# A change to a kernel

A Trainium2 kernel in raw Bass. Each change is traced through the code before it is run; then its result is given, and at the end why.

## The inputs

From the reference program:

~~~python
D_MODEL = 1024
BATCH = 1
SEQ = 1024
DEPTH = 1
DEC_BATCH = 8
DEC_SEQ = 8
PAST_LEN = 8192
PAGE_SIZE = 128
D_PLE = 256
A_HEADS = 8
A_HEAD_DIM = 64
A_WIDTH = A_HEADS * A_HEAD_DIM
DECAY_LORA = 64
AAA_LORA = 64
GATE_LORA = 128
GN_EPS_RWKV = 64e-5
B_HEADS = 4
B_QK_DIM = 64
B_V_DIM = 128
B_QK_WIDTH = B_HEADS * B_QK_DIM
B_WIDTH = B_HEADS * B_V_DIM
RET_CHUNK = 128
ROPE_BASE = 10000.0
GN_EPS = 1e-5
MIX_WIDTH = A_WIDTH + B_WIDTH
SHIFT_WIDTH = 3 * A_WIDTH + DECAY_LORA + AAA_LORA + GATE_LORA
IN_WIDTH = SHIFT_WIDTH + 2 * B_QK_WIDTH + 2 * B_WIDTH
N_GROUPS = 4
EXPERTS_PER_GROUP = 4
N_EXPERTS = N_GROUPS * EXPERTS_PER_GROUP
D_EXPERT = 256
TOP_K_INNER = 2
DEEPNORM_ALPHA = (2 * DEPTH) ** 0.25
DEEPNORM_BETA = (8 * DEPTH) ** -0.25
LN_EPS = 1e-5
kernel_name = "hybrid_rwkv7_retention_hmoe_step"
~~~

The reference program's inputs, by name, type and shape:

~~~text
x_prompt: float32 [1, 1024, 1024]
x_sample: float32 [8, 8, 1024]
p_prompt: float32 [1, 1, 1024, 256]
p_sample: float32 [1, 8, 8, 256]
state_wkv: float32 [1, 8, 8, 64, 64]
state_shift: float32 [1, 8, 1024]
state_ret: float32 [1, 8, 4, 64, 128]
w_in: float32 [1, 1024, 3328]
mu_shift: float32 [1, 1792]
w_decay_up: float32 [1, 64, 512]
decay_base: float32 [1, 512]
w_aaa_up: float32 [1, 64, 512]
aaa_base: float32 [1, 512]
w_gate_up: float32 [1, 128, 512]
k_k: float32 [1, 512]
k_a: float32 [1, 512]
r_k: float32 [1, 8, 64]
lnx_g: float32 [1, 8, 64]
lnx_b: float32 [1, 8, 64]
ret_gn_g: float32 [1, 4, 128]
ret_gn_b: float32 [1, 4, 128]
w_out: float32 [1, 1024, 1024]
ln1_g: float32 [1, 1024]
ln1_b: float32 [1, 1024]
router_coarse_w: float32 [1, 1024, 4]
router_coarse_b: float32 [1, 4]
router_fine_w: float32 [1, 1024, 16]
router_fine_b: float32 [1, 16]
expert_w1: float32 [1, 16, 1024, 256]
expert_w3: float32 [1, 16, 1024, 256]
expert_w2: float32 [1, 16, 256, 1024]
ln2_g: float32 [1, 1024]
ln2_b: float32 [1, 1024]
w_ple: float32 [1, 256, 1024]
w_ple_gate: float32 [1, 1024, 1024]
ple_norm_g: float32 [1, 1024]
~~~

## The kernel

This version passes the check below. Parts that the changes do not touch are left out, as marked.

~~~python
from contextlib import ExitStack
import numpy as np
import concourse.bass as bass
from concourse import mybir
F32 = mybir.dt.float32
F16 = mybir.dt.float16
U32 = mybir.dt.uint32
I32 = mybir.dt.int32
ALU = mybir.AluOpType
ACT = mybir.ActivationFunctionType
AX = mybir.AxisListType.X
P = 128
D = 1024
KD = D // P
# ... lines 15 to 18 left out
HA, NA = 8, 64
WA = HA * NA
HB, NK, NV = 4, 64, 128
SHIFT_W = 3 * WA + 64 + 64 + 128
# ... lines 23 to 30 left out
NT = SEQ // P
# ... lines 32 to 40 left out
LEVELS = 7
# ... lines 42 to 56 left out
VEC = ["decay_base", "aaa_base", "k_k", "k_a", "r_k", "lnx_g", "lnx_b", "ret_gn_g", "ret_gn_b"]
VEC_OFF = dict(zip(VEC, range(0, WA * 9, WA)))
VEC_N = WA * 9
# ... lines 60 to 141 left out
        self.sem = ctx.enter_context(nc.semaphore(name)) if ctx is not None else nc.alloc_semaphore(name)
# ... lines 143 to 146 left out
    def at(self, t, j=None):
        return (t * self.per + (self.per if j is None else j) + (1 if self.primed else 0)) * self.by
# ... lines 149 to 152 left out
def project(nc, soft, arena, x_all, w_mixed, w_plain, mu, proj, wx, ws, load_next):
# ... lines 154 to 156 left out
    kp = KD // pieces
    half = NSLICE // 4
    assert per % nb == 0 and nb % 2 == 0 and TILES // 2 >= pieces and NSLICE == 8 and MIXED == 4
    with ExitStack() as ctx:
# ... lines 161 to 194 left out
        with nc.Block() as block:
# ... lines 196 to 232 left out
            def _(pe):
                def two_slices(i, mixed):
                    width, s0 = wide[mixed], 0 if mixed else MIXED
                    for q in range(per):
# ... lines 237 to 246 left out
                        for k in range(KD):
                            if m == 0 and k % kp == 0:
                                pe.wait_ge(w_lo, (s0 + 2 * i + u) * pieces + k // kp + 1)
# ... lines 250 to 282 left out
            def _(act):
# ... lines 284 to 286 left out
                def split_w(s, c):
                    u, r, mixed = s % 2, slice(kp * c, kp * c + kp), s < MIXED
# ... lines 289 to 316 left out
            def _(dve):
# ... lines 318 to 320 left out
                def split_w(s, c):
                    dve.wait_ge(w_hi, s * pieces + c + 1)
                    u, r, mixed = s % 2, slice(kp * c, kp * c + kp), s < MIXED
# ... lines 324 to 354 left out
class Arena:
    PARTS = (("sh", SHIFT_W), ("curB", IN_W - SHIFT_W), ("fc", FC_N), ("bt", WA), ("kt", WA), ("gate", WA), ("kh", HB * NK),
             ("wlo", WA), ("wga", WA), ("mc", MC_N), ("mtu", HA * HALF), ("rest", HALF + P // 8))
    def __init__(self, nc, ctx):
        self.all = ctx.enter_context(nc.sbuf_tensor("arena", [P, sum(w for _, w in self.PARTS)], F32))
        at = 0
# ... lines 361 to 386 left out
def mixer(nc, const, arena, proj, fconst, s0T_d, r0_d, yT_d, wkv_p, ret_p, wkv_s, ret_s, w_out, wo_in, wx, ws, sorted_h):
    signals = []
    with ExitStack() as ctx:
# ... lines 390 to 403 left out
        sh = with_arena("sh", SHIFT_W)
        curB = with_arena("curB", IN_W - SHIFT_W)
        loraT = sb("loraT", [P, 2 * P])
        lw = sb("lw", [P, WA])
        ga = sb("ga", [P, WA])
        gate = with_arena("gate", WA)
        kk = sb("kk", [P, WA])
        kp = sb("kp", [P, WA])
        t1 = sb("t1", [P, WA])
        t3 = sb("t3", [P, WA])
        e1 = sb("e1", [P, WA])
        e2 = sb("e2", [P, WA])
        e3 = sb("e3", [P, WA])
# ... lines 417 to 419 left out
        bt = with_arena("bt", WA)
        kt = with_arena("kt", WA)
        bonus = two("bonus", [P, HA])
# ... lines 423 to 435 left out
        L, M, MT, X = ([z[:, 4 * g:4 * g + 4] for g in range(2)] for z in (L_all, M_all, MT_all, X_all))
        MTu = [z.rearrange("p (h t) -> p h t", h=HA) for z in (sb("mtu", [P, HA * HALF]), arena.part["mtu"])]
        spread = sb("spread", [TS, 3, WA])
# ... lines 439 to 441 left out
        S = sb("S", [P, HA // 2, NA])
        S0 = sb("S0", [P, HA // 2, 2, NA])
        R = sb("R", [P, HB // 2, 2, NV])
        t2 = sb("t2", [P, WA])
        y = sb("y", [P, HA + HB * 2, NA])
        sq = sb("sq", [P, WA])
        sg = sb("sg", [P, WA])
# ... lines 449 to 452 left out
        rv_spread = [past[0:TS, 512 * n:512 * n + 512] for n in range(3)] + [z[0:TS] for z in (kk, kp, t3, ga, e3)]
# ... lines 454 to 462 left out
        def v(name, width=WA):
            return vec[:, VEC_OFF[name]:VEC_OFF[name] + width]
        eye_c = mcs[:, MC_EYE:MC_EYE + HALF]
        def heads(x, n):
            return x.rearrange("p (h d) -> p h d", h=n)
# ... lines 468 to 479 left out
        bonus_d = sig("bonus_d", 3)
# ... lines 481 to 554 left out
        def later(t, n):
            return not isinstance(t, int) or t >= n
        @block.sync
        def _(sp):
            def load(t, u, k, sample=False):
                if later(t, 2):
# ... lines 561 to 563 left out
                if sample:
                    rows = proj[SAMPLE0:SAMPLE0 + DB * (DS + 1)].rearrange("(b t) c -> b t c", b=DB)
                    sp.dma_start(sh[u][0:TS, :], rows[:, 1:, 0:SHIFT_W]).then_inc(rwkv_in[u].sem, 16)
                    sp.dma_start(past[0:TS, :], rows[:, :DS, IN_W:]).then_inc(rwkv_in[u].sem, 16)
                    sp.dma_start(curB[u][0:TS, :], rows[:, 1:, SHIFT_W:IN_W]).then_inc(ret_in[u].sem, 16)
                else:
                    own = proj[1:1 + SEQ].rearrange("(n p) c -> n p c", p=P)[t]
                    sp.dma_start(sh[u][:], own[:, 0:SHIFT_W]).then_inc(rwkv_in[u].sem, 16)
# ... lines 572 to 587 left out
            load(NT, 0, NT // 2, sample=True)
# ... lines 589 to 612 left out
        def _(pe):
            mm = nc.tensor.matmul
            def f_loraT(t, u):
                pe.wait_ge(lora_d.sem, lora_d.at(t))
                pe.wait_ge(exp_a.sem, exp_a.at(t, 0))
                if later(t, 1):
                    pe.wait_ge(sc_d.sem, sc_d.at(t - 1))
                    pe.wait_ge(loff_a.sem, loff_a.at(t - 1))
                if later(t, 2):
                    pe.wait_ge(yT_a.sem, yT_a.at(t - 3))
                nc.tensor.transpose(B[0][:, 0:P], sh[u][:, 3 * WA:3 * WA + P], ident[:])
                nc.tensor.transpose(B[0][:, P:2 * P], sh[u][:, 3 * WA + P:3 * WA + 2 * P], ident[:]).then_inc(loraT_p.sem, 1)
# ... lines 625 to 641 left out
            def turn(t, u):
                srcs = [(e2, scaled_d, 4), (bt[u], scaled_d, 1), (e1, scaled_d, 3), (kt[u], scaled_d, 2)]
                for n, (src, s, j) in enumerate(srcs):
                    pe.wait_ge(s.sem, s.at(t, j))
                    if n >= 2:
                        pe.wait_ge(turn_a.sem, turn_a.at(t, n - 1))
                    for q in range(4):
                        m = nc.tensor.transpose(B[2 + n % 2][:, q * P:(q + 1) * P], src[:, q * P:(q + 1) * P], ident[:])
                    m.then_inc(turn_p.sem, 1)
                    if n == 2:
                        lower(t)
                pe.wait_ge(rot_d.sem, rot_d.at(t))
                pe.wait_ge(turn_a.sem, turn_a.at(t, 3))
                for q in range(4):
                    src = rot[:, q * P:(q + 1) * P] if q < 2 else qh[:, (q - 2) * P:(q - 1) * P]
                    m = nc.tensor.transpose(B[2][:, q * P:(q + 1) * P], src, ident[:])
                m.then_inc(turn_p.sem, 1)
                pe.wait_ge(turn_a.sem, turn_a.at(t, 4))
                for q in range(2):
                    m = nc.tensor.transpose(B[3][:, q * P:(q + 1) * P], rot[:, (q + 2) * P:(q + 3) * P], ident[:])
                m.then_inc(turn_p.sem, 1)
            def lower(t):
                pe.wait_ge(turn_a.sem, turn_a.at(t, 2))
                pe.wait_ge(exp_a.sem, exp_a.at(t))
                if later(t, 2):
# ... lines 667 to 673 left out
                if later(t, 1):
# ... lines 675 to 689 left out
            def grams(t, q):
# ... lines 691 to 693 left out
                elif q == 1:
                    pe.wait_ge(state_d.sem, state_d.at(t, 0))
                    if later(t, 1):
# ... lines 697 to 714 left out
            def level(t, j, last=LEVELS - 1, between=None):
                n = 2 * (j - 1)
                for g in range(2):
                    if j == 1:
                        pe.wait_ge(l_a.sem, l_a.at(t, g + 1))
                        pe.wait_ge(m0_d.sem, m0_d.at(t, g + 1))
                        pe.wait_ge(turn_a.sem, turn_a.at(t, 6))
                    else:
                        pe.wait_ge(m_d.sem, m_d.at(t, n - 2 + g + 1))
                    nc.tensor.nop(nofuse=True)
                    for h in range(4):
                        for c in (lo, hi):
                            m = mm(B[2 + g][c, h * HALF:(h + 1) * HALF], L[g][c, h], M[g][c, h], start=True, stop=True)
                    m.then_inc(x_p.sem, 1)
                if j == 1:
                    grams(t, 2)
                    pe.wait_ge(gram_d.sem, gram_d.at(t, 4))
                if between is not None:
                    between()
                for g in range(2):
                    pe.wait_ge(x_a.sem, x_a.at(t, n + g + 1))
                    if j == 1:
                        pe.wait_ge(m0_d.sem, m0_d.at(t, 2 + g + 1))
                    else:
                        pe.wait_ge(mt_d.sem, mt_d.at(t, n - 2 + g + 1))
                    nc.tensor.nop(nofuse=True)
                    if j < last:
                        for h in range(4):
                            for c in (lo, hi):
                                m = mm(B[4 + g][c, h * HALF:(h + 1) * HALF], MT[g][c, h], X[g][c, h], start=True, stop=True)
                        m.then_inc(m_p.sem, 1)
                    for h in range(4):
                        for c in (lo, hi):
                            m = mm(B[6 + g][c, h * HALF:(h + 1) * HALF], X[g][c, h], MT[g][c, h], start=True, stop=True)
                    m.then_inc(mt_p.sem, 1)
                    if j == 1 and g == 0:
                        grams(t, 3)
                if j == 1:
                    scores(t)
# ... lines 754 to 768 left out
            def chunk(t, u, i, sample, last):
                n = TS if sample else P
                vA, vB = sh[u], curB[u]
                pe.wait_ge(mt_d.sem, mt_d.at(t, 2 * last if sample else None))
                if not sample:
                    pe.wait_ge(state_d.sem, state_d.at(t, 0))
                for h in range(HB):
                    q, r = h // 2, slice(64 * (h % 2), 64 * (h % 2) + 64)
                    o = B[6][0:n, h * NV:(h + 1) * NV]
                    if sample:
# ... lines 779 to 781 left out
                    m = mm(o, scT[0:n, h, 0:n], vB[0:n, 512 + h * NV:512 + (h + 1) * NV], start=False, stop=sample or h % 2 == 1)
                m.then_inc(o_p.sem, 1)
                if not sample:
# ... lines 785 to 789 left out
                pe.wait_ge(x_a.sem, x_a.at(t, 2 * last if sample else None))
                value = [vA[0:n, 2 * WA + h * NA:2 * WA + (h + 1) * NA] for h in range(HA)]
                cols = [slice(h * NA, (h + 1) * NA) for h in range(HA)]
                if sample:
# ... lines 794 to 803 left out
                if later(t, 1):
                    turn_y(t - 1, 0)
                pe.wait_ge(w_a.sem, w_a.at(t))
                if not sample:
                    pe.wait_ge(mtu_g.sem, mtu_g.at(t))
                for h in range(HA):
                    if sample:
# ... lines 811 to 815 left out
                if later(t, 1):
                    turn_y(t - 1, 1)
                if sample:
                    token_sums(vblk_d, vnew_p, kt[u], rv_spread, (0, 1))
                pe.wait_ge(u_a.sem, u_a.at(t))
                pe.wait_ge(m_d.sem, m_d.at(t, 2 * last - 2 if sample else None))
                if not sample:
# ... lines 823 to 827 left out
                if sample:
# ... lines 829 to 878 left out
            def turn_y(t, n):
                s, b = ((yb_d, 1), (ya_d, 0))[n]
                if n == 0:
                    pe.wait_ge(exp_a.sem, exp_a.at(NT if later(t, NT - 1) and isinstance(t, int) else t + 2))
# ... lines 883 to 896 left out
            def body(t, u, i):
                turn(t, u)
                grams(t, 0)
                grams(t, 1)
                level(t, 1)
                level(t, 2, between=lambda: lower_off(t))
                level(t, 3)
                level(t, 4, between=lambda: f_loraT(t + 1, 1 - u))
                f_z(t + 1, 1 - u)
                level(t, 5)
# ... lines 907 to 911 left out
            def end():
                turn(NT, 0)
# ... lines 914 to 916 left out
                level(NT, 1, LEVELS_S - 1)
                ret_sums(0)
                ret_sums(1)
                level(NT, 2, LEVELS_S - 1)
# ... lines 921 to 927 left out
        def _(act):
            fn = nc.scalar.activation
            cp = nc.scalar.copy
            def f_lora(t, u):
                act.wait_ge(mix_d.sem, mix_d.at(t))
                w, g = sh[u][:, 3 * WA:3 * WA + 64], sh[u][:, 3 * WA + P:3 * WA + 2 * P]
# ... lines 934 to 946 left out
            def f_gate(t, u):
                act.wait_ge(z_p.sem, z_p.at(t, 3))
                if later(t, 2):
# ... lines 950 to 960 left out
            def turn(t):
                outs = [(arT[:, :, 0], 2, 512), (bT[:], 3, 512), (arT[:, :, 1], 2, 512), (kT[:], 3, 512), (qT[:], 2, 512), (kTr[:], 3, 256)]
                for n, (out, b, w) in enumerate(outs):
                    act.wait_ge(turn_p.sem, turn_p.at(t, n + 1))
                    cp(out, B[b][:, 0:w].rearrange("p (q t) -> p q t", t=P)).then_inc(turn_a.sem, 1)
                    if n == 2:
                        act.wait_ge(l_p.sem, l_p.at(t))
                        for g in range(2):
                            cp(L[g][:], B[g][:, 0:4 * HALF].rearrange("p (h t) -> p h t", t=HALF)).then_inc(l_a.sem, 1)
            def level(t, j, between=None):
                for g in range(2):
                    n = 2 * (j - 1) + g + 1
                    if g == 1 and between is not None:
                        between()
                    act.wait_ge(x_p.sem, x_p.at(t, n))
                    if j > 1:
                        act.wait_ge(mt_p.sem, mt_p.at(t, n - 2))
                    cp(X[g][:], B[2 + g][:, 0:4 * HALF].rearrange("p (h t) -> p h t", t=HALF)).then_inc(x_a.sem, 1)
# ... lines 979 to 994 left out
            def silu_in(t, u):
                if later(t, 1):
                    act.wait_ge(yb_d.sem, yb_d.at(t - 1))
                fn(sg[:], curB[u][:, 1024:1536], ACT.Tanh, scale=0.5).then_inc(sil_a.sem, 1)
            def tail(t, u, n, sample):
                if not sample:
# ... lines 1001 to 1003 left out
                if sample:
                    silu_in(t, u)
                if later(t, 1):
# ... lines 1007 to 1009 left out
                if later(t, 1):
                    turn_y(t - 1, 1)
                act.wait_ge(yb_d.sem, yb_d.at(t, 3))
                fn(sq[:], y[:, 8:16].rearrange("p h d -> p (h d)"), ACT.Square).then_inc(sq_a.sem, 1)
            def fetch(t, u, m):
                at = (u + m) % 2
                act.dma_start(raw[at], wx[EARLY_CHUNKS + TILE_CHUNKS * t + m]).then_inc(raw_in[at].sem, 16)
            def put(t, u, m):
                act.wait_ge(pair_d.sem, pair_d.at(t, m + 1))
                at = (u + m) % 2
                act.dma_start(ws[EARLY_CHUNKS + TILE_CHUNKS * t + m], pair[at]).then_inc(pair_out[at].sem, 16)
            def has_chunks(t):
                return not (isinstance(t, int) and t == NT - 1)
            def renew(t, u):
                if later(t, 1):
                    put(t - 1, 1 - u, TILE_CHUNKS - 1)
                if has_chunks(t):
                    if later(t, 1):
                        fetch(t, u, 0)
                    fetch(t, u, 1)
            def swap(t, u, m):
                if has_chunks(t):
                    put(t, u, m)
                    if m + 2 < TILE_CHUNKS:
                        fetch(t, u, m + 2)
            def chunk(t, u, i, m):
                if not has_chunks(t):
                    return
                at, earlier = (u + m) % 2, TILE_CHUNKS * i + (TILE_CHUNKS * u + m) // 2
                if later(t, 1) or m >= 2:
                    act.wait_ge(pair_out[at].sem, 16 * earlier)
                act.wait_ge(raw_in[at].sem, 16 * (earlier + 1))
                split_hi(nc.scalar, pair[at][:, 0], raw[at], W_SCALE).then_inc(pair_a.sem, 1)
            def eye(t):
                if later(t, 1):
                    act.wait_ge(x_p.sem, x_p.at(t - 1))
                for g in range(2):
                    cp(M[g][:], eye_c.unsqueeze(1).broadcast_to([P, 4, HALF])).then_inc(eye_a.sem, 1)
            def square_a(t):
                act.wait_ge(ya_d.sem, ya_d.at(t, 3))
                fn(t2[:], y[:, 0:8].rearrange("p h d -> p (h d)"), ACT.Square).then_inc(sq_a.sem, 1)
            def turn_y(t, n):
                if n == 0:
                    act.wait_ge(yT_out.sem, yT_out.at(t, 0))
                act.wait_ge(yT_p.sem, yT_p.at(t, n + 1))
                cp(yT[:, 4 - 4 * n:8 - 4 * n], B[1 - n][:].rearrange("p (k t) -> p k t", t=P)).then_inc(yT_a.sem, 1)
            def start():
                yT_a.prime(act)
                fetch(0, 0, 0)
                const.wait(act)
                eye(0)
                f_lora(0, 0)
                f_kksq(0)
                f_loraT(0)
                f_z(0, 0)
# ... lines 1065 to 1072 stand in the diff
                level(t, 2)
                lower_off(t)
                chunk(t, u, i, 0)
                chunk(t, u, i, 1)
                level(t, 3, lambda: swap(t, u, 0))
                f_lora(t + 1, 1 - u)
                swap(t, u, 1)
                f_kksq(t + 1)
                level(t, 4)
# ... lines 1082 to 1089 stand in the diff
                swap(t, u, 2)
                swap(t, u, 3)
                tail(t, u, P, False)
                eye(t + 1)
                chunk(t, u, i, 4)
            def end():
                turn(NT)
                sample_o()
                square_a(NT - 1)
                sample_w()
                level(NT, 1)
                level(NT, 2)
                tail(NT, 0, TS, True)
                square_a(NT)
                turn_y(NT, 0)
                turn_y(NT, 1)
            tiles(act, start, body, end)
        @block.vector
        def _(dve):
            tt = nc.vector.tensor_tensor
            ts = nc.vector.tensor_scalar
            stt = nc.vector.scalar_tensor_tensor
            def f_mix(t, u, k):
                dve.wait_ge(rwkv_in[u].sem, (k + 1) * 32)
                tt(sh[u][:], sh[u][:], past[:], ALU.add).then_inc(mix_d.sem, 1)
            def f_lora(t, u):
                dve.wait_ge(lora_a.sem, lora_a.at(t))
                g = sh[u][:, 3 * WA + P:3 * WA + 2 * P]
                ts(g, g, 0.5, 0.5, ALU.mult, ALU.add).then_inc(lora_d.sem, 1)
            def f_kk1(t, u):
                dve.wait_ge(mix_d.sem, mix_d.at(t))
                tt(kk[:], sh[u][:, WA:2 * WA], v("k_k"), ALU.mult).then_inc(kk_d.sem, 1)
                dve.wait_ge(kksq_a.sem, kksq_a.at(t))
                nc.vector.tensor_reduce(ss[:], heads(e3[:], HA), AX, ALU.add).then_inc(kk_d.sem, 1)
                dve.wait_ge(kk_d.sem, kk_d.at(t, 2))
                ts(ss[:], ss[:], 1e-24, None, ALU.max).then_inc(kk_d.sem, 1)
            def f_z(t):
                dve.wait_ge(z_p.sem, z_p.at(t, 1))
                tt(lw[:], B[1][:], v("decay_base"), ALU.add).then_inc(z_d.sem, 1)
                dve.wait_ge(z_p.sem, z_p.at(t, 2))
                tt(ga[:], B[0][:], v("aaa_base"), ALU.add).then_inc(z_d.sem, 1)
            def f_lwa(t):
                dve.wait_ge(tz_a.sem, tz_a.at(t, 1))
                ts(lw[:], lw[:], 1.0, W_CONST / 2, ALU.add, ALU.mult).then_inc(lwa_d.sem, 1)
                dve.wait_ge(tz_a.sem, tz_a.at(t, 2))
                ts(ga[:], ga[:], 0.5, 0.5, ALU.mult, ALU.add).then_inc(lwa_d.sem, 1)
            def f_kk2(t, u):
                dve.wait_ge(rn_g.sem, rn_g.at(t))
                tt(heads(kk[:], HA), heads(kk[:], HA), over(rn[:], NA), ALU.mult).then_inc(kk_d.sem, 1)
                dve.wait_ge(lwa_d.sem, lwa_d.at(t))
                dve.wait_ge(kk_d.sem, kk_d.at(t, 4))
                tt(bt[u][:], kk[:], ga[:], ALU.mult).then_inc(kk_d.sem, 1)
                if later(t, 2):
                    dve.wait_ge(ya_d.sem, ya_d.at(t - 2))
                stt(t1[:], ga[:], -1.0, v("k_a"), ALU.add, ALU.mult).then_inc(kk_d.sem, 1)
                dve.wait_ge(kk_d.sem, kk_d.at(t, 6))
                stt(kp[:], t1[:], 1.0, sh[u][:, WA:2 * WA], ALU.add, ALU.mult).then_inc(kk_d.sem, 1)
            def f_scale(t, u):
                dve.wait_ge(exp_a.sem, exp_a.at(t, 2))
                dve.wait_ge(kk_d.sem, kk_d.at(t, 7))
                tt(bt[u][:], bt[u][:], e3[:], ALU.mult).then_inc(scaled_d.sem, 1)
                tt(kt[u][:], kp[:], e3[:], ALU.mult).then_inc(scaled_d.sem, 1)
# ... lines 1152 to 1163 stand in the diff
                x = curB[u][:, 0:512].rearrange("p (n d) -> p n d", d=32)
                cos = fc[u][:, FC_COS:FC_COS + 32].unsqueeze(1).broadcast_to([P, 16, 32])
                sin = fc[u][:, FC_SIN:FC_SIN + 32].unsqueeze(1).broadcast_to([P, 16, 32])
                a4, b4 = (z[:].rearrange("p (h two d) -> p h two d", two=2, d=32) for z in (t3, t1))
                r4 = rot[:].rearrange("p (h two d) -> p h two d", two=2, d=32)
                tt(t3[:].rearrange("p (n d) -> p n d", d=32), x, cos, ALU.mult).then_inc(rot_d.sem, 1)
                tt(t1[:].rearrange("p (n d) -> p n d", d=32), x, sin, ALU.mult).then_inc(rot_d.sem, 1)
                dve.wait_ge(rot_d.sem, rot_d.at(t, 2))
                tt(r4[:, :, 0], a4[:, :, 0], b4[:, :, 1], ALU.subtract).then_inc(rot_d.sem, 1)
                tt(r4[:, :, 1], b4[:, :, 0], a4[:, :, 1], ALU.add).then_inc(rot_d.sem, 1)
                dve.wait_ge(rot_d.sem, rot_d.at(t, 4))
                for out, c0, col in ((qh, 0, FC_CROSS), (kh[u], 256, FC_KDEC)):
                    tt(heads(out[:], HB), heads(rot[:, c0:c0 + 256], HB), over(fc[u][:, col:col + HB], NK), ALU.mult).then_inc(rot_d.sem, 1)
            def lowers(t, c):
                m0 = c[:, MC_M0:MC_M0 + HALF].bitcast(U32).unsqueeze(1).broadcast_to([P, 4, HALF])
                dve.wait_ge(eye_a.sem, eye_a.at(t))
                dve.wait_ge(l0_p.sem, l0_p.at(t))
                dve.nop(nofuse=True)
                for g in range(2):
                    nc.vector.copy_predicated(M[g][:], m0, B[6 + g][:, 0:4 * HALF].rearrange("p (h t) -> p h t", t=HALF)).then_inc(m0_d.sem, 1)
                up = c[:, MC_LVL:MC_LVL + HALF].bitcast(U32).unsqueeze(1).broadcast_to([P, 4, HALF])
                dve.wait_ge(eye_g.sem, eye_g.at(t))
                for g in range(2):
                    dve.wait_ge(l_a.sem, l_a.at(t, g + 1))
                    dve.nop(nofuse=True)
                    nc.vector.copy_predicated(MT[g][:], up, L[g][:]).then_inc(m0_d.sem, 1)
            def grams(t, q, c):
                for h in (2 * q, 2 * q + 1):
                    dve.wait_ge(gram_p.sem, gram_p.at(t, h + 1))
                    tt(G[:, h].rearrange("p a b -> p (a b)"), B[(4 if q == 1 else 0) + h % 2][:, 0:3 * P], c[:, MC_GRAM:MC_GRAM + 3 * P], ALU.mult).then_inc(gram_d.sem, 1)
            def scores(t, c):
                dve.wait_ge(sc_p.sem, sc_p.at(t))
                for o in range(2):
                    dmask = c[:, MC_D + 256 * o:MC_D + 256 * o + 256].rearrange("p (h t) -> p h t", h=2)
                    tt(scT[:, o::2], B[o][:, 0:256].rearrange("p (h t) -> p h t", h=2), dmask, ALU.mult).then_inc(sc_d.sem, 1)
            def decayed_state(t, u):
                dve.wait_ge(exp_a.sem, exp_a.at(t))
                dve.wait_ge(state_d.sem, state_d.at(t, 0))
                for o in range(2):
                    r = slice(64 * o, 64 * o + 64)
                    decay = em[u][r, :, 0].unsqueeze(2).broadcast_to([64, 4, NA])
                    tt(S0[r, :, o], S[r], decay, ALU.mult).then_inc(s0_d.sem, 1)
            def level(t, j, c, last=LEVELS - 1):
                b, pairs = 1 << j, HALF >> (j + 1)
                def half(x, side):
                    return x.rearrange("p h (n two b) -> p h n two b", two=2, b=b)[:, :, :, side]
                def product(bank, side):
                    return half(bank[:, 0:4 * HALF].rearrange("p (h t) -> p h t", t=HALF), side)
                def own(at):
                    at += pair_at(j)
                    return c[:, at:at + pairs].bitcast(U32).unsqueeze(1).unsqueeze(3).broadcast_to([P, 4, pairs, b])
                for g in range(2):
                    n = 2 * (j - 1) + g + 1
                    if j == 1:
                        grams(t, 2 + g, c)
                    if j < last:
                        dve.wait_ge(m_p.sem, m_p.at(t, n))
                        dve.nop(nofuse=True)
                        nc.vector.copy_predicated(half(M[g], 0), own(MC_MM), product(B[4 + g], 0)).then_inc(m_d.sem, 1)
                    dve.wait_ge(mt_p.sem, mt_p.at(t, n))
                    dve.nop(nofuse=True)
                    nc.vector.copy_predicated(half(MT[g], 1), own(MC_MT), product(B[6 + g], 1)).then_inc(mt_d.sem, 1)
            def level6(t):
                dve.wait_ge(mt_p.sem, mt_p.at(t, 2 * MASKED + 1))
                dve.wait_ge(mtu_g.sem, mtu_g.at(t, 1))
                nc.vector.tensor_copy(MTu[1][lo], B[6][lo].rearrange("p (h d) -> p h d", d=64)).then_inc(mt_d.sem, 1)
            def moments(s, t, off, n, width, bank, dst):
                dve.wait_ge(bank[0].sem, bank[0].at(t))
                src = heads(bank[1][:], n)
                nc.vector.tensor_reduce(mean[:, off:off + n], src, AX, ALU.add).then_inc(s.sem, 1)
                dve.wait_ge(s.sem, s.at(t, 1))
                ts(mean[:, off:off + n], mean[:, off:off + n], 1.0 / width, None, ALU.mult).then_inc(s.sem, 1)
                dve.wait_ge(s.sem, s.at(t, 2))
                tt(dst, src, over(mean[:, off:off + n], width), ALU.subtract).then_inc(s.sem, 1)
            def variance(s, t, step, off, n, width, sqv, sq_step, eps):
                dve.wait_ge(sq_a.sem, sq_a.at(t, sq_step))
                nc.vector.tensor_reduce(var[:, off:off + n], heads(sqv[:], n), AX, ALU.add).then_inc(s.sem, 1)
                dve.wait_ge(s.sem, s.at(t, step))
                ts(var[:, off:off + n], var[:, off:off + n], 1.0 / width, eps, ALU.mult, ALU.add).then_inc(s.sem, 1)
            yA, yB = y[:, 0:8], y[:, 8:16].rearrange("p (h a) d -> p h (a d)", a=2)
            flatB, flatA = y[:, 8:16].rearrange("p h d -> p (h d)"), y[:, 0:8].rearrange("p h d -> p (h d)")
            def moments_b(t):
                if later(t, 1):
                    dve.wait_ge(yT_p.sem, yT_p.at(t - 1))
                moments(yb_d, t, HA, HB, NV, (o_p, B[6]), yB)
# ... lines 1249 to 1255 stand in the diff
                dve.wait_ge(dr_p.sem, dr_p.at(t))
                for h in range(HB):
                    q, r = h // 2, slice(64 * (h % 2), 64 * (h % 2) + 64)
                    stt(R[r, q, h % 2], R[r, q, h % 2], c[r, MC_CDEC + q:MC_CDEC + q + 1], B[7][r, q * NV:(q + 1) * NV], ALU.mult, ALU.add).then_inc(state_d.sem, 1)
                dve.wait_ge(ds_p.sem, ds_p.at(t))
                for o in range(2):
                    r = slice(64 * o, 64 * o + 64)
                    tt(S[r], B[5][r, 0:4 * NA].rearrange("p (q d) -> p q d", q=4), S0[r, :, o], ALU.add).then_inc(state_d.sem, 1)
                dve.wait_ge(state_d.sem, state_d.at(t, 6))
                tt(S[:], S[:], over(em[u][:, :, 1], NA), ALU.mult).then_inc(state_d.sem, 1)
                chunk(t, u, 4)
                moments_a(t, u, False)
            def norms1b(t):
                variance(yb_d, t, 4, HA, HB, NV, sq, 1, GN_EPS_B)
            def norms1a(t):
                variance(ya_d, t, 5, 0, HA, NA, t2, 2, GN_EPS_A)
            def norms1(t):
                norms1b(t)
                norms1a(t)
            def norms2(t):
                dve.wait_ge(rs_g.sem, rs_g.at(t, 1))
                tt(yB, yB, over(rs[:, HA:HA + HB], NV), ALU.mult).then_inc(yb_d.sem, 1)
                dve.wait_ge(yb_d.sem, yb_d.at(t, 6))
                tt(flatB, flatB, v("ret_gn_g"), ALU.mult).then_inc(yb_d.sem, 1)
                dve.wait_ge(yb_d.sem, yb_d.at(t, 7))
                tt(flatB, flatB, v("ret_gn_b"), ALU.add).then_inc(yb_d.sem, 1)
                gated_b(t)
            def gated_b(t):
                dve.wait_ge(yb_d.sem, yb_d.at(t, 8))
                stt(flatB, flatB, 0.5, sg[:], ALU.mult, ALU.mult).then_inc(yb_d.sem, 1)
            def scaled_a(t):
                dve.wait_ge(rs_g.sem, rs_g.at(t, 2))
                tt(yA, yA, over(rs[:, 0:HA], NA), ALU.mult).then_inc(ya_d.sem, 1)
                dve.wait_ge(ya_d.sem, ya_d.at(t, 7))
                tt(flatA, flatA, v("lnx_g"), ALU.mult).then_inc(ya_d.sem, 1)
                dve.wait_ge(ya_d.sem, ya_d.at(t, 8))
                tt(flatA, flatA, v("lnx_b"), ALU.add).then_inc(ya_d.sem, 1)
                dve.wait_ge(ya_d.sem, ya_d.at(t, 9))
                tt(flatA, flatA, t1[:], ALU.add).then_inc(ya_d.sem, 1)
            def gated_a(t, u):
                dve.wait_ge(gate_a.sem, gate_a.at(t))
                dve.wait_ge(ya_d.sem, ya_d.at(t, 10))
                tt(flatA, flatA, gate[u][:], ALU.mult).then_inc(ya_d.sem, 1)
            def norms3(t, u):
                scaled_a(t)
                gated_a(t, u)
            blk_s = mcs[0:TS, MC_BLK:MC_BLK + DB]
            def ret_spread():
                dve.wait_ge(exp_a.sem, exp_a.at(NT))
                for half in range(2):
                    for h in range(HB):
                        src = curB[0][0:TS, 512 + h * NV:512 + (h + 1) * NV].unsqueeze(1).broadcast_to([TS, 4, NV])
                        out = rv_spread[4 * half + h].rearrange("p (b d) -> p b d", b=4)
                        m = tt(out, src, blk_s[:, 4 * half:4 * half + 4].unsqueeze(2).broadcast_to([TS, 4, NV]), ALU.mult)
                        if h % 2 == 1:
                            m.then_inc(rblk_d.sem, 1)
            def ret_new(half):
                for q in range(2):
                    dve.wait_ge(rnew_p.sem, 2 * half + q + 1)
                    st = r0[:, 4 * half:4 * half + 4, q]
                    stt(st, st, mcs[:, MC_CDEC + q:MC_CDEC + q + 1], B[q][:].rearrange("p (b d) -> p b d", b=4), ALU.mult, ALU.add).then_inc(rnew_d.sem, 1)
            def head_spread(dst, source, done):
                for h in range(HA):
                    out = dst[h].rearrange("p (b d) -> p b d", b=DB)
                    m = tt(out, source(h).unsqueeze(1).broadcast_to([TS, DB, NA]), blk_s.unsqueeze(2).broadcast_to([TS, DB, NA]), ALU.mult)
                    if h % 2 == 1:
                        m.then_inc(done.sem, 1)
            def v_spread():
                dve.wait_ge(rnew_p.sem, 4)
                head_spread(rv_spread, lambda h: sh[0][0:TS, 2 * WA + h * NA:2 * WA + (h + 1) * NA], vblk_d)
            def v_sum(pairs):
                for j in pairs:
                    dve.wait_ge(vnew_p.sem, j + 1)
                    tt(s0T[:, :, j], B[(5, 7, 2, 3)[j]][:].rearrange("p (b d) -> p b d", b=DB), s0T[:, :, j], ALU.add).then_inc(vsum_d.sem, 1)
            def u_spreads():
                dve.wait_ge(u_a.sem, u_a.at(NT))
                dve.wait_ge(x_p.sem, x_p.at(NT, 2 * (LEVELS_S - 1)))
                dve.wait_ge(mt_p.sem, mt_p.at(NT, 2 * (LEVELS_S - 1)))
                head_spread(u_spread, lambda h: usb[0:TS, h], ublk_d)
            def u_sum(pairs):
                for j in pairs:
                    dve.wait_ge(unew_p.sem, j + 1)
                    st = s0T[:, :, j]
                    tt(st, B[(5, 7, 2, 3)[j]][:].rearrange("p (b d) -> p b d", b=DB), st, ALU.add).then_inc(usum_d.sem, 1)
                    dve.wait_ge(usum_d.sem, j + 1)
                    tt(st, st, over(em[0][:, j], NA), ALU.mult).then_inc(unew_d.sem, 1)
            def chunk(t, u, m):
                if isinstance(t, int) and t == NT - 1:
                    return
                at = (u + m) % 2
                dve.wait_ge(pair_a.sem, pair_a.at(t, m + 1))
                split_lo(nc.vector, pair[at][:, 1], raw[at], W_SCALE, pair[at][:, 0]).then_inc(pair_d.sem, 1)
            def start():
                nc.vector.memset(S[:], 0.0).then_inc(s_zero.sem, 1)
                nc.vector.memset(R[:], 0.0).then_inc(s_zero.sem, 1)
                nc.vector.memset(S0[:], 0.0).then_inc(s_zero.sem, 1)
                dve.wait_ge(s_zero.sem, 3)
                state_d.prime(dve)
                ya_d.prime(dve)
                const.wait(dve)
                f_mix(0, 0, 0)
                f_lora(0, 0)
                f_kk1(0, 0)
# ... lines 1359 to 1366 stand in the diff
                grams(t, 1, mc)
                level(t, 1, mc)
                scores(t, mc)
                decayed_state(t, u)
# ... lines 1371 to 1376 stand in the diff
                level(t, 3, mc)
                f_lora(t + 1, 1 - u)
                f_kk1(t + 1, 1 - u)
                if later(t, 1):
                    gated_b(t - 1)
                    scaled_a(t - 1)
                level(t, 4, mc)
                f_z(t + 1)
                chunk(t, u, 2)
                chunk(t, u, 3)
                if later(t, 1):
                    gated_a(t - 1, 1 - u)
                level(t, 5, mc)
# ... lines 1390 to 1399 stand in the diff
                grams(NT, 1, mcs)
                level(NT, 1, mcs, LEVELS_S - 1)
                scores(NT, mcs)
                ret_new(0)
                norms1(NT - 1)
                ret_new(1)
                norms2(NT - 1)
                level(NT, 2, mcs, LEVELS_S - 1)
                norms3(NT - 1, 1)
                v_spread()
                moments_b(NT)
                v_sum((0, 1))
                norms1b(NT)
                u_spreads()
                v_sum((2, 3))
                moments_a(NT, 0, True)
                u_sum((0, 1))
                norms1a(NT)
                norms2(NT)
                u_sum((2, 3))
                norms3(NT, 0)
            tiles(dve, start, body, end)
        @block.gpsimd
        def _(pool):
            tt = nc.gpsimd.tensor_tensor
            def f_rn(t):
                pool.wait_ge(kk_d.sem, kk_d.at(t, 3))
                tt(rn[:], ss[:], halves[:, 0:HA], ALU.pow).then_inc(rn_g.sem, 1)
            def eye(t):
                if later(t, 1):
                    pool.wait_ge(mt_p.sem, mt_p.at(t - 1))
                pool.nop(nofuse=True)
                nc.gpsimd.tensor_copy(MT_all[:], eye_c.unsqueeze(1).broadcast_to([P, HA, HALF])).then_inc(eye_g.sem, 1)
            def diagonal(t):
                pool.wait_ge(mt_d.sem, mt_d.at(t, 2 * MASKED))
                pool.nop(nofuse=True)
                nc.gpsimd.tensor_copy(MTu[1], MT_all[:]).then_inc(mtu_g.sem, 1)
                tt(MTu[0], MT_all[:], mc[:, MC_LO:MC_LO + 1].unsqueeze(2).broadcast_to([P, HA, HALF]), ALU.mult).then_inc(mtu_g.sem, 1)
            def tail(t, u):
                pool.wait_ge(sil_a.sem, sil_a.at(t))
                tt(sg[:], sg[:], one[:].broadcast_to([P, WA]), ALU.add).then_inc(sil1_g.sem, 1)
                pool.wait_ge(sil1_g.sem, sil1_g.at(t))
                tt(sg[:], sg[:], curB[u][:, 1024:1536], ALU.mult).then_inc(sil_g.sem, 1)
            def norms(t):
                pool.wait_ge(yb_d.sem, yb_d.at(t, 5))
                tt(rs[:, HA:], var[:, HA:], halves[:, 0:HB], ALU.pow).then_inc(rs_g.sem, 1)
                pool.wait_ge(ya_d.sem, ya_d.at(t, 6))
                tt(rs[:, 0:HA], var[:, 0:HA], halves[:, 0:HA], ALU.pow).then_inc(rs_g.sem, 1)
            def scaled_b(t):
                rows = y[:, 8:16].rearrange("p (h a) d -> p h (a d)", a=2)
                flat = y[:, 8:16].rearrange("p h d -> p (h d)")
# ... lines 1451 to 1464 left out
            def body(t, u, i):
                if later(t, 1):
# ... lines 1467 to 1492 left out
def merge(nc, soft, x_rows, shift_p, shift_s, yT_d, wo, wo_in, w_router, vec2, ident_d, ident, halves, h_rows, h_dram, logits, rc, rconst, rc_in):
    pieces = 4
    kp = KD // pieces
    with ExitStack() as ctx:
# ... lines 1497 to 1526 left out
        with nc.Block() as block:
# ... lines 1528 to 1534 left out
            def pieces_of(half):
                for c in range(pieces):
                    r, cols = slice(kp * c, kp * c + kp), slice(512 * half, 512 * half + 512)
# ... lines 1538 to 1577 left out
            def _(pe):
                def mix(t, u, i):
                    pe.wait_ge(y_lo.sem, y_lo.at(t))
                    for half in range(2):
                        for k in range(KD):
                            if isinstance(t, int) and t == 0 and k % kp == 0:
                                pe.wait_ge(wo_lo.sem, pieces * half + k // kp + 1)
# ... lines 1585 to 1587 left out
                def turn(t, u):
                    pe.wait_ge(h_d.sem, h_d.at(t))
                    for half in range(2):
                        pe.wait_ge(turn_a.sem, turn_a.at(t, 0))
                        for q in range(4):
                            k = 4 * half + q
                            m = nc.tensor.transpose(B[4 + half][:, q * P:(q + 1) * P], h[u][:, k * P:(k + 1) * P], ident[:])
                        m.then_inc(turn_p.sem, 1)
# ... lines 1596 to 1604 left out
                with pe.Fori(0, NT // 2) as i:
                    mix(2 * i + 1, 1, i)
                    turn(2 * i, 0)
                    router(2 * i, 0)
                    mix(2 * i + 2, 0, i + 1)
                    turn(2 * i + 1, 1)
                    router(2 * i + 1, 1)
                turn(NT, 0)
# ... lines 1613 to 1669 left out
def route(nc, soft, weights, logits, h_rows, rc, rc_in, slot_u, weight, tile_expert, done_at, sorted_h):
    n = TILES
    with ExitStack() as ctx:
# ... lines 1673 to 1698 left out
        with nc.Block() as block:
# ... lines 1700 to 1726 left out
            def _(dve):
# ... lines 1728 to 1733 left out
                def first_max(out, x, floor):
                    then(tt(pr[:], x, floor, ALU.is_ge))
                    then(tt(pr[:], pr[:], prio.unsqueeze(1).broadcast_to([P, n, 4]), ALU.mult))
                    then(red(pm[:], pr[:], AX, ALU.max))
# ... lines 1738 to 1741 left out
                then(red(cmax[:], coarse, AX, ALU.max))
# ... lines 1743 to 1746 left out
                then(red(f4[:], prod[:].rearrange("p n g j -> p n j g"), AX, ALU.add))
                then(red(v1[:], f4[:], AX, ALU.max))
# ... lines 1749 to 1751 left out
                then(red(v2[:], d[:], AX, ALU.max))
# ... lines 1753 to 1767 left out
                then(red(ntl[:], cmp[:], AX, ALU.add))
                before = rc[:, RC_LT:RC_LT + NE * NE].rearrange("p (a b) -> p a b", a=NE)
                then(tt(tri16[:], before, ntl[:].unsqueeze(1).broadcast_to([P, NE, NE]), ALU.mult))
                then(red(tb[:], tri16[:], AX, ALU.add))
# ... lines 1772 to 1775 left out
                for k in range(2):
                    then(tt(hit[:], slot[:], flat[k], ALU.mult))
                    then(red(slot_f[:, k], hit[:], AX, ALU.add))
# ... lines 1779 to 1785 left out
                then(red(te[:], cmp2[:], AX, ALU.add))
# ... lines 1787 to 1789 left out
                then(red(z[:], ex[:], AX, ALU.add))
# ... lines 1791 to 1813 left out
def experts(nc, soft, weights, ident, tile_expert, done_at, sorted_h, sorted_y, const, w_ple, w_pgate, vec3):
# ... lines 1815 to 1818 left out
    sh, sy = (x.rearrange("(j p) d -> j p d", p=P) for x in (sorted_h, sorted_y))
    with ExitStack() as ctx:
# ... lines 1821 to 1845 left out
        with nc.Block() as block:
            def tiles(eng, step, turn=None, rest=None):
                with eng.Fori(0, NJ // AHEAD - 1) as i:
                    for b in range(1, AHEAD + 1):
                        step(AHEAD * i + b, b, i)
                    if turn is not None:
                        turn(i)
# ... lines 1853 to 1873 left out
            def _(pool):
                for u in range(AHEAD):
                    pool.dma_start(x[u][:], sh[u]).then_inc(x_in[u].sem, 16)
                const.load(pool, w_ple, vec3)
                with pool.Fori(0, NJ // AHEAD - 1) as i:
                    const.load_part(pool, w_pgate, i)
                    for u in range(AHEAD):
                        j = AHEAD * i + u
                        pool.wait_ge(turn_p.sem, turn_p.at(j))
                        pool.dma_start(x[u][:], sh[j + AHEAD]).then_inc(x_in[u].sem, 16)
                const.load_part(pool, w_pgate, KD - 1)
            @block.tensor
            def _(pe):
                mm = nc.tensor.matmul
                def turn(j, b, i):
                    w, u = b % AHEAD, b % 2
                    pe.wait_ge(x_in[w].sem, (i + b // AHEAD + 1) * 16)
                    for half in range(2):
                        if not (isinstance(j, int) and j == 0):
                            pe.wait_ge(x_d.sem, x_d.at(j - 1, half + 1))
                        for q in range(4):
                            k = 4 * half + q
                            m = nc.tensor.transpose(B[2 + half][:, q * P:(q + 1) * P], x[w][:, k * P:(k + 1) * P], ident[:])
                        m.then_inc(turn_p.sem, 1)
# ... lines 1898 to 1934 left out
                def step(j, b, i):
                    old = expert_of(j - 1)
                    turn(j + 1, b + 1, i)
# ... lines 1938 to 1941 left out
                turn(0, 0, 0)
                up(0, 0, expert_of(0))
                turn(1, 1, 0)
# ... lines 1945 to 2064 left out
def finish(nc, soft, const, ident, halves, h_dram, slot_u, weight, sorted_y, pT_d, out_d):
    with ExitStack() as ctx:
# ... lines 2067 to 2083 left out
        turn_b, gate_b = ([ctx.enter_context(nc.psum_tensor(f"fi_{n}{b}", [P, 512], F32)) for b in range(2)] for n in ("turn", "gate"))
# ... lines 2085 to 2101 left out
        with nc.Block() as block:
# ... lines 2103 to 2154 left out
            def _(pe):
# ... lines 2156 to 2167 left out
                def turn(t):
                    pe.wait_ge(h_d.sem, h_d.at(t))
                    for half in range(2):
                        if t > 0:
                            pe.wait_ge(turn_d.sem, turn_d.at(t - 1, half + 1))
                        for c in range(4):
                            n = 4 * half + c
                            m = nc.tensor.transpose(turn_b[half][:, c * P:(c + 1) * P], h[t % 3][:, n * P:(n + 1) * P], ident[:])
                        m.then_inc(turn_p.sem, 1)
# ... lines 2177 to 2185 left out
                turn(0)
                for t in range(TILES):
                    gated(t, 0)
                    if t < NT:
                        turn(t + 1)
# ... lines 2191 to 2288 left out
def program(nc, a, o):
# ... lines 2290 to 2292 left out
    sorted_h = nc.dram_tensor("sorted_h", (SLOTS, D), F32, kind="Internal").ap()
    sorted_y = nc.dram_tensor("sorted_y", (SLOTS, D), F32, kind="Internal").ap()
# ... lines 2295 to 2376 left out
~~~

## The check

Each version is built for the chip and then run in the instruction-level simulator with its race detector on. The run must end, and the outputs must be finite and agree with the reference within bounds. A version can fail by a data race, a semaphore race, a deadlock, NaN or inf, wrong values, a read of memory that it has not written, or a refusal by the build. The simulator fills memory that was never written with NaN and refuses most reads of bytes that still belong to an earlier tile.

## Change 1, to the kernel above

~~~diff
--- before.py
+++ after.py
@@ -1065,8 +1065,8 @@
                 f_gate(0, 0)
                 f_exp(0, 0)
             def body(t, u, i):
+                turn(t)
                 renew(t, u)
-                turn(t)
                 if later(t, 1):
                     square_a(t - 1)
                 level(t, 1)
@@ -1082,8 +1082,8 @@
                 f_loraT(t + 1)
                 chunk(t, u, i, 2)
                 chunk(t, u, i, 3)
+                level(t, 5)
                 f_z(t + 1, 1 - u)
-                level(t, 5)
                 f_gate(t + 1, 1 - u)
                 level6(t)
                 f_exp(t + 1, 1 - u)
@@ -1152,12 +1152,13 @@
                 tt(e1[:], e1[:], sh[u][:, 0:WA], ALU.mult).then_inc(scaled_d.sem, 1)
                 dve.wait_ge(exp_a.sem, exp_a.at(t, 3))
                 stt(e2[:], kk[:], -1.0, e2[:], ALU.mult, ALU.mult).then_inc(scaled_d.sem, 1)
+            def f_bonus(t, u):
                 dve.wait_ge(rot_d.sem, rot_d.at(t))
-                tt(t1[:], sh[u][:, 0:WA], kp[:], ALU.mult).then_inc(bonus_d.sem, 1)
+                tt(t3[:], sh[u][:, 0:WA], kp[:], ALU.mult).then_inc(bonus_d.sem, 1)
                 dve.wait_ge(bonus_d.sem, bonus_d.at(t, 1))
-                tt(t1[:], t1[:], v("r_k"), ALU.mult).then_inc(bonus_d.sem, 1)
+                tt(t3[:], t3[:], v("r_k"), ALU.mult).then_inc(bonus_d.sem, 1)
                 dve.wait_ge(bonus_d.sem, bonus_d.at(t, 2))
-                nc.vector.tensor_reduce(bonus[u][:], heads(t1[:], HA), AX, ALU.add).then_inc(bonus_d.sem, 1)
+                nc.vector.tensor_reduce(bonus[u][:], heads(t3[:], HA), AX, ALU.add).then_inc(bonus_d.sem, 1)
             def f_rot(t, u, k):
                 dve.wait_ge(ret_in[u].sem, (k + 1) * 32)
                 dve.wait_ge(kk_d.sem, kk_d.at(t, 7))
@@ -1249,7 +1250,7 @@
             def moments_a(t, u, sample):
                 moments(ya_d, t, 0, HA, NA, (y_p, B[4]), yA)
                 dve.wait_ge(sil_g.sem, sil_g.at(t))
-                dve.wait_ge(bonus_d.sem, bonus_d.at(t if sample else t + 1))
+                dve.wait_ge(bonus_d.sem, bonus_d.at(t))
                 tt(heads(t1[:], HA), heads(sh[u][:, 2 * WA:3 * WA], HA), over(bonus[u][:], NA), ALU.mult).then_inc(ya_d.sem, 1)
             def tail(t, u, c):
                 moments_b(t)
@@ -1359,8 +1360,8 @@
                 f_z(0)
                 f_lwa(0)
                 f_kk2(0, 0)
+                f_scale(0, 0)
                 f_rot(0, 0, 0)
-                f_scale(0, 0)
             def body(t, u, i):
                 lowers(t, mc)
                 grams(t, 0, mc)
@@ -1371,6 +1372,7 @@
                 if later(t, 1):
                     norms1(t - 1)
                 level(t, 2, mc)
+                f_bonus(t, u)
                 chunk(t, u, 0)
                 f_mix(t + 1, 1 - u, i + u)
                 chunk(t, u, 1)
@@ -1390,10 +1392,11 @@
                 f_lwa(t + 1)
                 f_kk2(t + 1, 1 - u)
                 level6(t)
+                f_scale(t + 1, 1 - u)
                 f_rot(t + 1, 1 - u, i + u)
-                f_scale(t + 1, 1 - u)
                 tail(t, u, mc)
             def end():
+                f_bonus(NT, 0)
                 ret_spread()
                 lowers(NT, mcs)
                 grams(NT, 0, mcs)
~~~

### Trace

1. The hunks, in order.
 - ACT `body`: `turn(t)` moves ahead of `renew(t, u)` (`turn_p`, `l_p`, raw/pair slots, `pair_d`).
 - ACT `body`: `level(t, 5)` moves ahead of `f_z(t + 1, 1 - u)` (`x_p`, `mt_p`, `x_a`, `tz_a`).
 - DVE: the bonus leaves `f_scale` for a new `f_bonus`, with scratch t3 instead of t1.
 - `moments_a` waits `bonus_d.at(t)` in both cases.
 - DVE start and body: `f_scale` precedes `f_rot`. `f_bonus(t, u)` follows level 2, and `f_bonus(NT, 0)` opens `end`.

2. Can `turn` before `renew` block? ACT `turn(t)` needs PE transposes, which need `scaled_d`, `rot_d.at(t)` and `exp_a.at(t)`. On DVE, `f_scale(t)` and `f_rot(t)` precede `tail(t-1)`, and ACT `f_exp(t)` was in the previous body. DVE `tail(t-1)` contains `chunk(.., 4)`, which needs `pair_a`; ACT issued that chunk at the end of the previous body. Nothing printed in `turn` needs the put or fetches of `renew`.

3. Slots for t=1, u=1: `put(0, 0, 4)` uses slot 0 and waits `pair_d.at(0, 5)`. Then `fetch(1,1,0)` fills slot 1, last used by chunk 3 of tile 0, whose `swap(.., 3)` waited `pair_d`. `fetch(1,1,1)` fills slot 0 after the put's wait. ACT `chunk(1,..,0)` comes after level 2, so both fetches are issued. The internal order of `renew` is intact, also at the last tile, where `has_chunks` is false.

4. Does level 5 before `f_z` make a cycle? PE issues `f_z(t+1)` and then level 5. ACT level 5 therefore needs PE past `f_z`, whose lora input comes from `f_loraT(t+1)`, earlier on ACT. Z banks 1 and 0 are drained by DVE `f_z(t+1)`, placed before DVE level 5 and not waiting on `tz_a`. DVE `f_lwa(t+1)`, which does wait on it, follows level 5. PE `f_z` is left out; the printed consumers give no need for ACT's tanh result. DVE `gated_a(t-1)` uses an earlier `gate_a`. No cycle shows.

5. Is `f_scale` legal before `f_rot`? It waits `exp_a.at(t,2)`, `kk_d.at(t,7)` and, before e2, `exp_a.at(t,3)`, reads kp, kk, e3 and sh, and updates bt, e1, e2 in place and writes kt. `f_rot` writes t3, t1, rot, qh, kh, none of which `f_scale` reads. ACT `f_exp` is left out; its printed e1, e2, e3 results have no use for rot. PE still waits separately on `rot_d.at(t)`.

6. Does the later bonus find its inputs? In body t, kp was written by `f_kk2(t)` in the previous body (or start). Its next writer, `f_kk2(t+1)`, comes after level 5, while `f_bonus(t)` is after level 2. `sh[u][:, 0:WA]` stays live because `moments_a(t)` still reads V of the same buffer later; the loader's exact waits are omitted. `f_mix(t+1)` writes the other sh.

7. Does t3 clash? `f_rot(t)` reads it for rot, and `f_bonus` waits `rot_d.at(t)`. The multiplies and reduce are separated by `bonus_d` 1 and 2. The next writer is `f_rot(t+1)`, behind `f_kk1`'s own `kk_d` waits on later DVE increments. The Trainium skill's ScalarE/VectorE strict FIFO puts those increments after the reduce.

8. Why t3, and is t1 intact? `moments_a(t-1)` leaves the bonus product in t1, and `scaled_a(t-1)` reads it in body t after level 3. `f_bonus(t)` falls between them, so t1 would have been destroyed; t3 is not. `f_rot(t+1)` writes t1 before `tail(t)`, and its `rot_d.at(t+1,4)` wait retires the reads before `moments_a(t)` writes. `f_kk2(t+1)` writes t1 after `scaled_a(t-1)`.

9. Counts: `bonus_d` is declared 3 per tile. At tile 0, `moments_a` waits 3 and `f_bonus(0)` has made 3. Tile 4: 15 and 15. Tile NT=8: 27, and `f_bonus(NT,0)` supplies the ninth triple. Keeping `t + 1` would have waited for the next body; the edit removes that. bonus[u] has its writer ordered by this wait.

10. At the end, `ret_spread` writes kp and t3 through `rv_spread[4]` and `[5]`. The multiply that reads kp is behind `bonus_d.at(NT,1)`. The reduce reading t3 is followed by five other DVE writes before t3's turn; it is a write after a read on one FIFO engine whose next op starts after the pipe empties. No stale read arises. t1 from `moments_a(NT-1)` survives until `norms3(NT-1, 1)`.

11. Operands: t3 is a [P, 512] F32 SBUF tile like t1, with start alignment suited to the same ops, and no space is added.

12. Weighing: no fault is found in the printed lines. The riskiest new access is the t3 scratch around `f_rot` and `ret_spread`, closed by `rot_d.at(t)` and DVE order. The remaining risk is an omitted wait on `bonus_d` or in PE `f_z`. The forecast is that the version passes.

Verdict before the run: it passes the check (chance of passing: 84 in 100).

### Result

The version failed with a data race.

~~~text
RaceCondition: Single-core race (core 0)
WRITE(mx_t3) without proper synchronization with prior op READ(mx_t3) which is DVE instruction #937, but this WRITE is only synchronized with DVE instructions through #936.
Prior Instruction I-8178 : DVE TensorReduce wait:S[mx_bonus_d]>=26 out=[dt.float32@mx_bonus0_set:[[8, 128], [1, 8]]] in=[dt.float32@mx_t3_set:[[512, 128], [64, 8], [1, 64]]] op=AluOpType.add axis=AxisListType.X  update:S[mx_bonus_d]++1
Current Instruction I-8185 : DVE TensorTensor out=[dt.float32@mx_t3_set:[[512, 64], [1, 512]]] in=[dt.float32@mx_curB0_set+640:[[1536, 64], [0, 4], [1, 128]], dt.float32@mx_mcs_set+1158:[[1163, 64], [1, 4], [0, 128]]] op=AluOpType.mult  update:S[mx_rblk_d]++1
~~~

## Trying a fix

The current op, I-8185, is the `ret_spread` multiply for half 1, h 1: its `curB` offset 640 is 512 + 128, and its target `rv_spread[5]` is t3. The prior op, I-8178, is the reduce of `f_bonus(NT, 0)`, DVE #937, which reads t3. The 26 in its own wait is `bonus_d.at(NT, 2)`; its increment makes 27. `ret_spread` waits only `exp_a.at(NT)`, so the write is ordered only through #936, the r_k multiply. Step 10 counted five writes between them, but none carries a wait that reaches the reduce. Moving the bonus to t3 and placing `f_bonus(NT, 0)` directly before `ret_spread` set this off. The repair waits for 27 before t3 is overwritten; at the head of `ret_spread` it covers the write to kp as well. In the body, `f_rot(t + 1)` is already behind later `kk_d` waits.

~~~diff
--- before.py
+++ after.py
@@ -1304,4 +1304,5 @@
             def ret_spread():
                 dve.wait_ge(exp_a.sem, exp_a.at(NT))
+                dve.wait_ge(bonus_d.sem, bonus_d.at(NT))
                 for half in range(2):
                     for h in range(HB):
~~~

`bonus_d.at(NT)` is 27, reached by the ninth triple, and all three increments stand earlier on DVE in `f_bonus(NT, 0)`, so the wait cannot deadlock. It orders the reduce before every `ret_spread` write, t3 included. No count or space changes. The remaining risk is a second race further into `end`, on a left-out reader or wait; the eight tiles before it raised none, which weighs towards a pass. Chance of passing: 91 in 100.

The patched version passed the check.

The run confirms that the wait for 27 orders the reduce before the write of t3, and that no second fault showed behind it; the patched version was not run on a chip. The patch cures the reported race and keeps the whole change. A wait just before the sixth, at half 1, h 1, is another possible place.

## Why change 1 failed

The deciding rule comes from the message: queue order on DVE does not count as synchronization. Before the change the bonus used t1, which is not in `rv_spread`, and the waits on `rot_d` covered the last reads of t3.

Likely only the checker objects. The Trainium skill's PSUM page gives VectorE a strict FIFO queue, and its VectorE page says that one intervening DVE op removed the measured stale read-after-write.

The trace in hindsight. Step 10 found the right pair but closed it with "a write after a read on one FIFO engine whose next op starts after the pipe empties". Queue order was taken as synchronization. The VectorE page says that the DRAIN is no visibility fence and that an op that is not held starts earlier, and the kernel puts DVE semaphore waits between dependent DVE instructions. Listing the DVE waits between the reduce and the write would have shown the gap.

Step 7 had the right test for the loop: `f_kk1` waits for DVE increments made after the reduce. The same test applied in step 10 would have found nothing to close it. The patched version leaves the loop as it was, and it passed.

Step 12 makes the same mistake as step 10 when it names "DVE order" as what closes the access around `ret_spread`.

To carry over. When a scratch buffer is swapped or a block is moved, look up every alias of the new buffer, including lists such as `rv_spread`. For its next writer, find a wait or an explicit drain that reaches the last reader's completion, even when both are on the same engine.
